# A change to a kernel

A Trainium2 kernel in raw Bass. Each change is traced through the code before it is run; then its result is given, and at the end why.

## The inputs

From the reference program:

~~~python
D_MODEL = 2048
BATCH = 1
SEQ = 256
DEPTH = 1
D_MIX = 2 * D_MODEL
D_A = D_MIX // 2
CHUNK_A = 128
N_GROUPS_A = 16
D_HEAD_A = D_A // N_GROUPS_A
D_SSM = D_MIX - D_A
SSM_HEAD_DIM = 64
N_SSM_HEADS = D_SSM // SSM_HEAD_DIM
N_SSM_GROUPS = 8
HEADS_PER_GROUP = N_SSM_HEADS // N_SSM_GROUPS
D_STATE = 128
SSM_CONV = 4
SSD_CHUNK = 128
D_XBC = D_SSM + 2 * N_SSM_GROUPS * D_STATE
D_IN = 2 * D_A + D_SSM + D_XBC + N_SSM_HEADS
D_FF = 5632
FFN_CONV = 3
D_PLE = 256
EPS = 1e-6
kernel_name = "hybrid_gmlp_ssd_convffn_ple"
_drawn_inputs = setup_inputs
def setup_inputs(seed: int = 0) -> dict:
    key = jax.random.key(seed)
    ks = jax.random.split(key, 32)
    f32 = jnp.float32
    nrm = lambda k, shape, scale: jax.random.normal(k, shape, f32) * scale
    gain = lambda k, n: 1.0 + 0.05 * jax.random.normal(k, (DEPTH, n), f32)
    dt0 = jnp.exp(jax.random.uniform(ks[5], (DEPTH, N_SSM_HEADS), f32,
                                     np.log(1e-3).astype(np.float32), np.log(1e-1).astype(np.float32)))
    dt_bias = dt0 + jnp.log(-jnp.expm1(-dt0))
    return {
        "x": jax.random.normal(ks[0], (BATCH, SEQ, D_MODEL), f32),
        "p": jax.random.normal(ks[1], (DEPTH, BATCH, SEQ, D_PLE), f32),
        "norm_mix_g": gain(ks[2], D_MODEL),
        "w_in": nrm(ks[3], (DEPTH, D_MODEL, D_IN), D_MODEL ** -0.5),
        "ln_a_g": gain(ks[4], D_A),
        "ln_a_b": nrm(ks[6], (DEPTH, D_A), 0.02),
        "w_s": nrm(ks[7], (DEPTH, N_GROUPS_A, CHUNK_A, CHUNK_A), CHUNK_A ** -0.5),
        "b_s": 1.0 + nrm(ks[8], (DEPTH, N_GROUPS_A, CHUNK_A), 0.1),
        "norm_a_g": gain(ks[9], D_A),
        "conv_ssm_w": nrm(ks[10], (DEPTH, SSM_CONV, D_XBC), SSM_CONV ** -0.5),
        "conv_ssm_b": nrm(ks[11], (DEPTH, D_XBC), 0.02),
        "dt_bias": dt_bias,
        "a_log": jnp.log(jax.random.uniform(ks[12], (DEPTH, N_SSM_HEADS), f32, 1.0, 16.0)),
        "d_skip": 1.0 + nrm(ks[13], (DEPTH, N_SSM_HEADS), 0.1),
        "ssm_norm_g": gain(ks[14], D_SSM),
        "w_out": nrm(ks[15], (DEPTH, D_MIX, D_MODEL), D_MIX ** -0.5),
        "norm_ffn_g": gain(ks[16], D_MODEL),
        "w_up": nrm(ks[17], (DEPTH, D_MODEL, 2 * D_FF), D_MODEL ** -0.5),
        "conv_ffn_w": nrm(ks[18], (DEPTH, FFN_CONV, 2 * D_FF), FFN_CONV ** -0.5),
        "conv_ffn_b": nrm(ks[19], (DEPTH, 2 * D_FF), 0.02),
        "w_down": nrm(ks[20], (DEPTH, D_FF, D_MODEL), D_FF ** -0.5),
        "norm_ple_g": gain(ks[21], D_MODEL),
        "w_ple_gate": nrm(ks[22], (DEPTH, D_MODEL, D_MODEL), D_MODEL ** -0.5),
        "w_ple": nrm(ks[23], (DEPTH, D_PLE, D_MODEL), D_PLE ** -0.5),
        "norm_final_g": 1.0 + 0.05 * jax.random.normal(ks[24], (D_MODEL,), f32),
    }
def setup_inputs(seed=0):
    import zlib
    import numpy as np
    out = dict(_drawn_inputs(seed))
    spreads = {}
    factors = {'ln_a_g': 4.049,
     'ln_a_b': 22.097,
     'conv_ssm_b': 4.062,
     'conv_ffn_b': 5.389,
     'norm_ple_g': 8.0}
    for name, (base, spread) in spreads.items():
        noise = np.random.default_rng([zlib.crc32(name.encode()), seed]).standard_normal(out[name].shape)
        drawn = base * np.exp(spread * noise) if base else spread * noise
        out[name] = __import__('jax').numpy.asarray(drawn.astype(out[name].dtype))
    for name, factor in factors.items():
        out[name] = (out[name] * factor).astype(out[name].dtype)
    return out
~~~

## The kernel

This version passes the check below. Parts that the changes do not touch are left out, as marked.

~~~python
from contextlib import ExitStack
import concourse.bass as bass
from concourse import mybir
F32 = mybir.dt.float32
F32R = mybir.dt.float32r
ALU = mybir.AluOpType
ACT = mybir.ActivationFunctionType
AX = mybir.AxisListType
P = 128
SEQ = 256
NT = SEQ // P
D = 2048
KD = D // P
NB = 512
NBLK = D // NB
BT = NB // P
# ... lines 17 to 20 left out
HEADS = GROUPS * HPG
D_FF = 5632
KF = D_FF // P
FB = D_FF // NB
D_PLE = 256
# ... lines 26 to 31 stand in the diff
G0 = Z0 + NBLK
V0 = G0 + GROUPS
O0 = V0 + 2 * NBLK
F0 = O0 + 2 * NBLK
CHUNK_D = (F0 + 2 * FB) * CB
# ... lines 37 to 42 stand in the diff
C_MIX, C_FFN, C_PLE, C_A, C_SSM, C_BS = 0, 16, 32, 48, 64, 80
C_CONV = 96
C_CONVF = C_CONV + GROUPS * BT * 5
N_PRM = C_CONVF + 2 * KF * 4
class Order:
    def __init__(self, sem):
        self.sem, self.n, self.i, self.per = sem, 0, 0, 0
    def mark(self, instruction):
        instruction.then_inc(self.sem, 1)
        self.n += 1
    def wait(self, engine):
        engine.wait_ge(self.sem, self.per * self.i + self.n)
    def enter(self, i, per, first=0):
        self.i, self.per, self.first, self.start = i, per, first, self.n
# ... lines 57 to 61 left out
def build(nc, x, xT, wstream, wdt, prm_d, rows_d, wsT_d, ln_d, pT_d, gf_d, out):
    ctx = ExitStack()
    with ctx:
        def sb(stack, name, shape, dt=F32):
            return stack.enter_context(nc.sbuf_tensor(name, shape, dt))
        def sem(name):
            return ctx.enter_context(nc.semaphore(name))
        h = sb(ctx, "h", [P, NT * D])
        h3 = h[:, :].rearrange("p (t d) -> p t d", t=NT)
        aH = sb(ctx, "aH", [P, KD, SEQ], F32R)
        aL = sb(ctx, "aL", [P, KD, SEQ], F32R)
        raw = sb(ctx, "raw", [P, SLOTS, KC, NB])
        wH = sb(ctx, "wH", [P, SLOTS, KC, NB], F32R)
        wL = sb(ctx, "wL", [P, SLOTS, KC, NB], F32R)
        prm = sb(ctx, "prm", [P, N_PRM])
        ident = sb(ctx, "ident", [P, P])
        ones = sb(ctx, "ones", [P, P])
        rb = sb(ctx, "rb", [P, SEQ])
        dg = sb(ctx, "dg", [P, NT, P])
# ... lines 81 to 89 left out
        half, eps, inv_d, inv_g = (cols(8) for _ in range(4))
# ... lines 91 to 93 left out
        ssP, sP, rP = cols(8, NT, NBLK), cols(2), cols(2)
        ssF, sF, rF = cols(8, NT, NBLK), cols(2), cols(2)
# ... lines 96 to 111 left out
        rows = sb(mix, "rows", [P, 3, HEADS])
# ... lines 113 to 118 left out
        xTs = sb(start, "xTs", [P, KD, SEQ])
        wdtr = sb(start, "wdtr", [P, KD, HEADS])
# ... lines 121 to 149 left out
        junk = cfG[:, :, :].rearrange("p (t a) c -> p t (a c)", t=NT)
        praw = xf[:, 0:KC, 2:2 + SEQ]
        ffn.close()
        last = ExitStack()
        pw = sb(last, "pw", [P, NT, D])
        gate = sb(last, "gate", [P, NT, NB])
        gf = sb(last, "gf", [P, D])
        last.close()
        ps = [ctx.enter_context(nc.psum_tensor(f"ps{n}", [P, NB], F32)) for n in range(8)]
        def tok_bank(block, t):
            return ps[2 * (block % 2) + t]
# ... lines 161 to 169 stand in the diff
        wdth_ready, wdtl_ready, dtmm_done, csmm_done = (
            sem(n) for n in ("wdth_ready", "wdtl_ready", "dtmm_done", "csmm_done"))
        wpad_ready, dtt_ready, dtu_ready, dte_ready, adt_ready, ea_ready = (
            sem(n) for n in ("wpad_ready", "dtt_ready", "dtu_ready", "dte_ready", "adt_ready", "ea_ready"))
        dttr_done = sem("dttr_done")
        cv0_ready, conv_ready, silu_ready = sem("cv0_ready"), sem("conv_ready"), sem("silu_ready")
        ua_ready, diff_done, exp_ready = sem("ua_ready"), sem("diff_done"), sem("exp_ready")
        xtr_done, scores_done, tok_ready = sem("xtr_done"), sem("scores_done"), sem("tok_ready")
        btok_ready, ct_ready = sem("btok_ready"), sem("ct_ready")
        xd_ready, yx_ready, st_done, st_ready = sem("xd_ready"), sem("yx_ready"), sem("st_done"), sem("st_ready")
        m_ready, y_done, y_ready = sem("m_ready"), sem("y_done"), sem("y_ready")
        ssg_ready, rg_ready, yn_ready = sem("ssg_ready"), sem("rg_ready"), sem("yn_ready")
        ytr_done, yh_ready, yl_ready = sem("ytr_done"), sem("yh_ready"), sem("yl_ready")
        ws_in, ws_ready, mv_ready, rs_ready, vn_ready = (
            sem(n) for n in ("ws_in", "ws_ready", "mv_ready", "rs_ready", "vn_ready"))
        sg_done, ya_ready, ssa_ready, yatr_done, yah_ready, yal_ready = (
            sem(n) for n in ("sg_done", "ya_ready", "ssa_ready", "yatr_done", "yah_ready", "yal_ready"))
        sa_ready, ra_ready = sem("sa_ready"), sem("ra_ready")
        hcopy_done, ssh_ready, htr_done, fh_ready, fl_ready = (
            sem(n) for n in ("hcopy_done", "ssh_ready", "htr_done", "fh_ready", "fl_ready"))
        sh_ready, rh_ready = sem("sh_ready"), sem("rh_ready")
        pads_ready, fpads_ready = sem("pads_ready"), sem("fpads_ready")
        fc0_ready, fconv_ready, fsilu_ready, gu_ready, guh_ready, gul_ready = (
# ... lines 193 to 200 stand in the diff
        by_gpsimd = (yx_ready, hcopy_done)
        act_order, dve_order, pool_order = Order(sem("act_order")), Order(sem("dve_order")), Order(sem("pool_order"))
# ... lines 203 to 219 stand in the diff
                pool.sem_inc(first, 1)
            tt = pool.tensor_tensor
            order = pool_order
            def rsqrt(dst, src, inverse, done):
                order.mark(tt(dst, src, inverse[:, 0:NT], ALU.mult))
                order.wait(pool)
                order.mark(tt(dst, dst, eps[:, 0:NT], ALU.add))
                order.wait(pool)
                tt(dst, dst, half[:, 0:NT], ALU.pow).then_inc(done, 1)
            pool.memset(eps, EPS).then_inc(const_ready, 1)
            pool.memset(inv_d, 1.0 / D).then_inc(const_ready, 1)
            pool.memset(inv_g, 1.0 / GC).then_inc(const_ready, 1)
            pool.memset(half, -0.5).then_inc(const_ready, 1)
            pool.memset(ones[:, :], 1.0).then_inc(const_ready, 1)
            pool.memset(ident[:, :], 0.0).then_inc(const_ready, 1)
            pool.wait_ge(const_ready, 6)
            pool.affine_select(out=ident[:, :], in_=ident[:, :], compare_op=ALU.not_equal, fill=1.0, base=0,
                               pattern=[[-1, P]], channel_multiplier=1).then_inc(const_ready, 1)
            pool.affine_select(out=upper[:, :], in_=ones[:, :], compare_op=ALU.is_ge, fill=0.0, base=0,
                               pattern=[[1, P]], channel_multiplier=-1).then_inc(masks_ready, 1)
            pool.affine_select(out=lower[:, :], in_=ones[:, :], compare_op=ALU.is_ge, fill=0.0, base=-1,
                               pattern=[[-1, P]], channel_multiplier=1).then_inc(masks_ready, 1)
            pool.wait_ge(masks_ready, 2)
            pool.tensor_copy(lowerR[:, :], lower[:, :]).then_inc(masks_ready, 1)
            for part in (wdtH, wdtL):
                pool.memset(part[:, :, HEADS:P].bitcast(F32), 0.0).then_inc(wpad_ready, 1)
            pool.wait_ge(ss0_ready, 1)
# ... lines 247 to 252 stand in the diff
            pool.memset(xs[:, :, 0:3], 0.0).then_inc(pads_ready, 1)
            pool.wait_ge(adt_ready, 2)
            pool.wait_ge(ea_ready, 1)
            def ln_factors(i):
                pool.wait_ge(ws_in, i * 32 + 32)
                pool.wait_ge(mv_ready, i + 1)
                order.mark(tt(rs, mv[:, :, 1], eps, ALU.add))
                order.wait(pool)
                tt(rs, rs, half, ALU.pow).then_inc(rs_ready, 1)
                pool.wait_ge(rs_ready, i * 2 + 1)
                tt(nm, mv[:, :, 0], rs, ALU.mult).then_inc(rs_ready, 1)
                pool.affine_select(out=wsT, in_=wsT, compare_op=ALU.is_ge, fill=0.0, base=0,
                                   pattern=[[0, BT], [1, P]], channel_multiplier=-1).then_inc(ws_ready, 1)
            def window(g, one, two):
                if two:
# ... lines 268 to 276 left out
                    order.wait(pool)
# ... lines 278 to 313 left out
            with pool.Fori(0, NBLK) as n:
                pool.wait_ge(dve_evac, n * 2 + (V_O + 2) + 1)
                pool.tensor_copy(h3[:, :, bass.ds(n * NB, NB)], hb).then_inc(hcopy_done, 1)
# ... lines 317 to 320 left out
            for t in range(NT):
                pool.tensor_scalar(dg[:, t, :], ident[:, :], rH[:, t:t + 1], None, ALU.mult).then_inc(dg_ready, 1)
            with pool.Fori(0, NBLK // 2) as i:
                pool.wait_ge(dve_evac, i * 2 + (V_D + 1) + 1)
                pool.tensor_copy(h3[:, :, bass.ds(i * 2 * NB, NB)], hb).then_inc(hcopy_done, 1)
# ... lines 326 to 332 stand in the diff
                act.sem_inc(first, 1)
            fn = act.activation
            order = act_order
            def split(r, j):
                act.wait_ge(raw_in[j], r * 16 + 16)
                act.wait_ge(chunk_used, r * SLOTS + (j + 1 - SLOTS))
                fn(wH[:, j, :, :], raw[:, j, :, :], ACT.Copy).then_inc(wh_ready, 1)
            def splits(lo, hi):
                while lo < hi:
                    if lo % SLOTS == 0 and hi - lo >= 2 * SLOTS:
                        with act.Fori(lo // SLOTS, hi // SLOTS) as r:
                            for j in range(SLOTS):
                                split(r, j)
                        lo = hi // SLOTS * SLOTS
                    else:
                        split(lo // SLOTS, lo % SLOTS)
                        lo += 1
            def evac_high(dst, banks, k0, col):
                for m in range(BT):
                    ins = fn(dst[:, bass.ds(k0 + m, 1), :].rearrange("p a c -> p (a c)"),
# ... lines 353 to 368 stand in the diff
                    if k < 2 * SLOTS:
                        act.wait_ge(raw_in[j], 16)
# ... lines 371 to 386 stand in the diff
                act.wait_ge(chunk_used, (b + 1) * CB)
                for t in range(NT):
                    ins = fn(z4[:, 2 * b:2 * b + 2, t, :], tok_bank(b, t)[:, :].rearrange("p (g c) -> p g c", g=2),
                             ACT.Silu, scale=r0[:, t:t + 1])
                ins.then_inc(act_evac, 1)
# ... lines 392 to 395 left out
                fn(dtT[0:HEADS, :], ps[4][0:HEADS, 0:SEQ], ACT.Copy).then_inc(dtt_ready, 1)
                act.wait_ge(rbmm_done, 1)
                fn(rb[:, :], ps[6][:, 0:SEQ], ACT.Copy).then_inc(rb_ready, 1)
# ... lines 399 to 401 left out
                act.wait_ge(rows_in, 16)
                order.wait(act)
                fn(dte, dte, ACT.Exp, scale=-1.0).then_inc(dte_ready, 1)
                fn(rows[:, 1, :], rows[:, 1, :], ACT.Exp).then_inc(dte_ready, 1)
# ... lines 406 to 408 left out
                fn(ed[:, :], ps[7][:, P:P + HEADS], ACT.Exp).then_inc(ea_ready, 1)
# ... lines 410 to 426 left out
            def y_evac(g):
                act.wait_ge(ytr_done, g)
                for m in range(2):
                    ins = fn(yBH[:, bass.ds(g * 2 + (m - 2), 1), :].rearrange("p a c -> p (a c)"),
                             ps[5][:, m * SEQ:(m + 1) * SEQ], ACT.Copy,
                             scale=prm[:, bass.ds(g * 2 + (C_SSM + m - 2), 1)])
                ins.then_inc(yh_ready, 1)
            def window(g, s, two):
# ... lines 435 to 440 left out
                for m in range(BT):
                    w = C_CONV + 5 * m
                    ins = fn(cv[:, m, :], xs[:, m, 3:3 + SEQ], ACT.Identity,
                             scale=prm[:, bass.ds(g * (5 * BT) + (w + 3), 1)],
# ... lines 445 to 473 left out
            def v_window(i, s, ssd):
                act.wait_ge(chunk_used, i * (2 * CB) + (V0 + 1) * CB)
                act.wait_ge(sg_done, i + 1)
                act.dma_start(wsT, wsT_d[i]).then_inc(ws_in, 16)
                act.dma_start(lnr, ln_d[i].partition_broadcast(P)).then_inc(ws_in, 16)
                if ssd:
                    xtok_evac(GROUPS)
                for t in range(NT):
                    ins = fn(v[:, t, :], tok_bank(0, t)[:, :], ACT.Gelu_apprx_tanh, scale=r0[:, t:t + 1])
                ins.then_inc(act_evac, 1)
                s(0, 2)
                if ssd:
                    state_evac(GROUPS)
                s(2, 5)
                if ssd:
                    gated_norm(GROUPS)
                s(5, 7)
# ... lines 491 to 497 stand in the diff
                ins.then_inc(act_evac, 1)
                s(CB, CB + 3)
                act.wait_ge(ya_ready, i + 1)
# ... lines 501 to 506 stand in the diff
                s(CB + 5, 2 * CB)
            def vu_splits(i):
                def s(lo, hi):
                    for c in range(lo, hi):
# ... lines 511 to 522 stand in the diff
                        split(n * 4 + (3 + 2 * O0 + c // 4), c % 4)
                s(0, CB + 1)
                act.wait_ge(dve_evac, n * 2 + (V_O + 2) + 1)
                for t in range(NT):
                    ins = fn(junk[:, t, :], hb[:, t, :], ACT.Square, accum_out=ssH[:, t, bass.ds(n, 1)])
                ins.then_inc(ssh_ready, 1)
                s(CB + 1, CB + 3)
                act.wait_ge(htr_done, n + 1)
                evac_high(aH, 4, n * BT, C_FFN).then_inc(fh_ready, 1)
                s(CB + 3, 2 * CB)
            act.wait_ge(rbmm_done, 2)
            fn(rb[:, :], ps[6][:, 0:SEQ], ACT.Copy).then_inc(rb_ready, 1)
            act.wait_ge(hcopy_done, NBLK + 1)
            with act.Fori(0, FB) as i:
                for b, cf in enumerate((cfG, cfU)):
                    def s(lo, hi):
                        for c in range(lo, hi):
                            split(i * 4 + (3 + 2 * F0 + 2 * b + c // 4), c % 4)
# ... lines 541 to 543 left out
                    for m in range(BT):
                        w = C_CONVF + 4 * (m + b * KF)
                        ins = fn(cf[:, m, :], xf[:, m, 2:2 + SEQ], ACT.Identity,
                                 scale=prm[:, bass.ds(i * (4 * BT) + (w + 2), 1)],
# ... lines 548 to 566 left out
            for n in range(NBLK):
# ... lines 568 to 574 left out
                if n % 2 == 0:
                    splits(q + 1, q + 6)
                    act.wait_ge(htr_done, NBLK + 1 + n // 2)
                    evac_high(aH, 4, n * BT, C_PLE).then_inc(fh_ready, 1)
# ... lines 579 to 582 left out
            for n in range(NBLK):
                act.wait_ge(chunk_used, CHUNK_P + n + 1)
                for t in range(NT):
                    ins = fn(pw[:, t, n * NB:(n + 1) * NB], tok_bank(n, t)[:, :], ACT.Copy)
                ins.then_inc(act_evac, 1)
                if n == 0:
                    act.dma_start(gf[:, :], gf_d.partition_broadcast(P)).then_inc(gf_in, 16)
                if n == 1:
                    act.wait_ge(htr_done, NBLK + 3)
                    evac_high(aH, 4, 1 * BT, C_PLE).then_inc(fh_ready, 1)
                if n < NBLK - 1:
                    splits(q, q + 1)
                    q += 1
            act.wait_ge(htr_done, NBLK + 4)
            evac_high(aH, 4, 3 * BT, C_PLE).then_inc(fh_ready, 1)
# ... lines 598 to 604 stand in the diff
                    ins = fn(gate[:, t, :], tok_bank(n, t)[:, :], ACT.Sigmoid, scale=rP[:, t:t + 1])
                ins.then_inc(act_evac, 1)
                act.wait_ge(hf_ready, n + 1)
                for t in range(NT):
                    ins = fn(junk[:, t, :], h3[:, t, n * NB:(n + 1) * NB], ACT.Square, accum_out=ssF[:, t, n:n + 1])
                ins.then_inc(ssf_ready, 1)
# ... lines 611 to 616 stand in the diff
                dve.sem_inc(first, 1)
            tt, stt, ts = dve.tensor_tensor, dve.scalar_tensor_tensor, dve.tensor_scalar
            order = dve_order
            def split(r, j):
                dve.wait_ge(wh_ready, r * SLOTS + (j + 1))
                tt(wL[:, j, :, :], raw[:, j, :, :], wH[:, j, :, :].bitcast(F32), ALU.subtract).then_inc(wl_ready, 1)
            def splits(lo, hi):
                while lo < hi:
                    if lo % SLOTS == 0 and hi - lo >= 2 * SLOTS:
                        with dve.Fori(lo // SLOTS, hi // SLOTS) as r:
                            for j in range(SLOTS):
                                split(r, j)
                        lo = hi // SLOTS * SLOTS
                    else:
                        split(lo // SLOTS, lo % SLOTS)
                        lo += 1
            def evac_low(dst, high, banks, k0, col):
                for m in range(BT):
                    ins = stt(dst[:, bass.ds(k0 + m, 1), :].rearrange("p a c -> p (a c)"),
                              ps[banks + m // 2][:, (m % 2) * SEQ:(m % 2 + 1) * SEQ],
                              prm[:, bass.ds(k0 + (col + m), 1)],
# ... lines 638 to 656 stand in the diff
            dve.wait_ge(r0_ready, 1)
            dve.wait_ge(rows_in, 16)
            for t in range(NT):
                ins = stt(dtu[:, t * HEADS:(t + 1) * HEADS], ps[5][:, t * HEADS:(t + 1) * HEADS], r0[:, t:t + 1], rows[:, 0, :],
                          ALU.mult, ALU.add)
# ... lines 662 to 665 left out
            order.wait(dve)
            order.mark(dve.reciprocal(dtq, dtq))
            order.wait(dve)
            order.mark(tt(dte, dte, dtq, ALU.mult))
            order.wait(dve)
            order.mark(tt(dtq, dte, dte, ALU.mult))
            order.wait(dve)
            terms = 8
            order.mark(ts(acc, dtq, 1.0 / (2 * terms + 1), None, ALU.mult))
            for n in range(terms - 1, 0, -1):
                order.wait(dve)
                order.mark(stt(acc, acc, 1.0 / (2 * n + 1), dtq, ALU.add, ALU.mult))
            order.wait(dve)
            order.mark(stt(acc, acc, 1.0, dte, ALU.add, ALU.mult))
            order.mark(ts(dtu, dtu, 0.0, None, ALU.max))
            order.wait(dve)
# ... lines 682 to 707 left out
            def output(g):
# ... lines 709 to 719 left out
                tt(y[:, :, :], y[:, :, :], z4[:, bass.ds(g - 1, 1), :, :].rearrange("p g t c -> p (g t) c"),
                   ALU.mult).then_inc(y_ready, 1)
# ... lines 722 to 729 left out
            def window(g, b, s, two):
                dve.wait_ge(chunk_used, g * CB + (G0 + 1) * CB)
# ... lines 732 to 739 left out
                for tap in (2, 1, 0):
                    for m in range(BT):
                        ins = stt(cv[:, m, :], xs[:, m, tap:tap + SEQ],
                                  prm[:, bass.ds(g * (5 * BT) + (C_CONV + 5 * m + tap), 1)], cv[:, m, :],
                                  ALU.mult, ALU.add)
                    if tap:
                        order.mark(ins)
# ... lines 747 to 754 stand in the diff
                    s(c)
                if two:
                    y_evac(g)
                s(6)
                s(7)
            window(0, 0, lambda c: split(3 + 2 * G0 + c // 4, c % 4), False)
# ... lines 761 to 766 left out
            def v_window(i, s, ssd):
                if ssd:
                    products_evac(GROUPS)
                s(0, 1)
                dve.wait_ge(act_evac, i * 2 + (A_VU + 1))
                for t in range(NT):
                    for gg in range(BT):
                        ins = dve.bn_stats(bst[:, t * BT + gg, :], v[:, t, gg * P:(gg + 1) * P])
                order.mark(ins)
                order.wait(dve)
                s(1, 2)
                for n in range(NT * BT):
                    ins = dve.bn_aggr(mv[:, n, :], bst[:, n, :])
                ins.then_inc(mv_ready, 1)
                s(2, 3)
                dve.wait_ge(rs_ready, i * 2 + 2)
                for t in range(NT):
                    for gg in range(BT):
                        n = t * BT + gg
                        ins = ts(v[:, t, gg * P:(gg + 1) * P], v[:, t, gg * P:(gg + 1) * P],
                                 rs[:, n:n + 1], nm[:, n:n + 1], ALU.mult, ALU.subtract)
                order.mark(ins)
                s(3, 4)
                if ssd:
                    output(GROUPS)
                dve.wait_ge(ws_in, i * 32 + 32)
                order.wait(dve)
                order.mark(tt(v, v, lnr[:, 0, :].unsqueeze(1).broadcast_to([P, NT, NB]), ALU.mult))
                order.wait(dve)
                tt(v, v, lnr[:, 1, :].unsqueeze(1).broadcast_to([P, NT, NB]), ALU.add).then_inc(vn_ready, 1)
                s(4, 7)
                if ssd:
                    y_evac(GROUPS)
                s(7, CB)
            def u_window(i, s):
                s(CB, CB + 1)
                dve.wait_ge(act_evac, i * 2 + (A_VU + 2))
                dve.wait_ge(sg_done, i + 2)
                for t in range(NT):
                    for gg in range(BT):
                        ins = stt(u[:, t, gg * P:(gg + 1) * P], ps[4 + t][:, gg * P:(gg + 1) * P],
                                  prm[:, bass.ds(i * BT + (C_BS + gg), 1)], u[:, t, gg * P:(gg + 1) * P],
                                  ALU.add, ALU.mult)
                ins.then_inc(ya_ready, 1)
                s(CB + 1, CB + 6)
                dve.wait_ge(yah_ready, i + 1)
                evac_low(yAL, yAH, 6, i * BT, C_A).then_inc(yal_ready, 1)
                s(CB + 6, 2 * CB)
            def vu_splits(i):
                def s(lo, hi):
                    for c in range(lo, hi):
                        split(i * 4 + (3 + 2 * V0 + c // 4), c % 4)
                return s
            v_window(0, vu_splits(0), True)
            u_window(0, vu_splits(0))
            with dve.Fori(1, NBLK) as i:
                order.enter(i, 3, 1)
                v_window(i, vu_splits(i), False)
                u_window(i, vu_splits(i))
# ... lines 826 to 832 stand in the diff
                    for c in range(lo, hi):
                        split(n * 4 + (3 + 2 * O0 + c // 4), c % 4)
# ... lines 835 to 840 stand in the diff
                s(0, CB)
                dve.wait_ge(chunk_used, n * (2 * CB) + (O0 + 2) * CB)
                for t in range(NT):
                    ins = stt(hb[:, t, :], tok_bank(1, t)[:, :], rA[:, t:t + 1], hb[:, t, :], ALU.mult, ALU.add)
                ins.then_inc(dve_evac, 1)
                s(CB, CB + 4)
                dve.wait_ge(fh_ready, n + 1)
                evac_low(aL, aH, 4, n * BT, C_FFN).then_inc(fl_ready, 1)
                s(CB + 4, 2 * CB)
            dve.wait_ge(ssh_ready, NBLK + 1)
            dve.reduce_sum(sH, ssH, AX.X).then_inc(sh_ready, 1)
            dve.wait_ge(rb_ready, 2)
            dve.wait_ge(fpads_ready, 1)
            with dve.Fori(0, FB) as i:
                order.enter(i, 2)
                for b, cf in enumerate((cfG, cfU)):
                    def s(lo, hi):
                        for c in range(lo, hi):
                            split(i * 4 + (3 + 2 * F0 + 2 * b + c // 4), c % 4)
                    dve.wait_ge(chunk_used, i * (2 * CB) + (F0 + 1 + b) * CB)
# ... lines 861 to 866 left out
                    for tap in (1, 0):
# ... lines 868 to 871 left out
                        if tap:
                            order.mark(ins)
                            s(2, 3)
                            order.wait(dve)
# ... lines 876 to 895 left out
            for n in range(NBLK):
                q = CHUNK_D + (n + 1) * CF + SLOTS
                dve.wait_ge(chunk_used, CHUNK_D + (n + 1) * CF)
# ... lines 899 to 904 left out
                if n % 2 == 0:
                    splits(q + 1, q + 7)
                    dve.wait_ge(fh_ready, NBLK + 1 + n // 2)
                    evac_low(aL, aH, 4, n * BT, C_PLE).then_inc(fl_ready, 1)
# ... lines 909 to 913 left out
            dve.reduce_sum(sP, ssP, AX.X).then_inc(sp_ready, 1)
            for n in range(1, NBLK):
                splits(q, q + 1)
                q += 1
                if n == 1:
                    dve.wait_ge(fh_ready, NBLK + 3)
                    evac_low(aL, aH, 4, 1 * BT, C_PLE).then_inc(fl_ready, 1)
            dve.wait_ge(fh_ready, NBLK + 4)
# ... lines 922 to 928 stand in the diff
                order.wait(dve)
                tt(h3[:, :, blk], h3[:, :, blk], gate[:, :, :], ALU.add).then_inc(hf_ready, 1)
# ... lines 931 to 955 stand in the diff
                for kk in range(KC):
                    for m in range(BT):
                        out_m = ps[2 * (blk % 2) + m // 2][:, (m % 2) * SEQ:(m % 2 + 1) * SEQ]
                        for n, (w, a) in enumerate(((wH, aH), (wH, aL), (wL, aH))):
                            ins = mm(out_m, w[:, slot, kk, m * P:(m + 1) * P], a[:, k0 + kk, :],
                                     start=first and kk == 0 and n == 0 and m % 2 == 0,
                                     stop=last and kk == KC - 1 and n == 2, skip_group_check=True)
                ins.then_inc(chunk_used, 1)
# ... lines 964 to 981 left out
            def ssd_scores(g):
# ... lines 983 to 990 left out
                for c in range(NT):
                    chunk = slice(c * P, (c + 1) * P)
                    ins = mm(ps[5][:, (c + 1) * P:(c + 2) * P], cv[:, 2, chunk], cv[:, 3, chunk], start=True, stop=True)
                ins.then_inc(scores_done, 1)
            def ssd_states(g):
                pe.wait_ge(btok_ready, g + 1)
                pe.wait_ge(xd_ready, g + 1)
                mm(ps[4][:, 0:GC], btok[:, :], xdd[:, :], start=True, stop=True).then_inc(st_done, 1)
            def ssd_outputs(g):
# ... lines 1000 to 1006 left out
                mm(ps[7][:, 0:GC], ct[:, :], stT[:, :], start=True, stop=True).then_inc(y_done, 1)
            def ssd_transposes(g):
                pe.wait_ge(yn_ready, g + 1)
                for m in range(2):
                    for t in range(NT):
# ... lines 1012 to 1017 stand in the diff
                for c in range(CB):
                    if b == 0:
                        pe.wait_ge(al_ready, 2 * c + 2)
                    tok_chunk(b * CB + c, c % SLOTS, aH, aL, KC * c, b, c == 0, c == CB - 1)
            pe.wait_ge(wdtl_ready, 1)
# ... lines 1023 to 1029 left out
            pe.wait_ge(act_evac, A_Z + 3)
# ... lines 1031 to 1136 left out
            with pe.Fori(0, NBLK // 2) as i:
                for b in range(2):
                    pe.wait_ge(dve_evac, i * 2 + (V_D - 1 + b) + 1)
                    for c in range(CF):
                        if KC * c % BT == 0:
                            pe.wait_ge(gul_ready, KC * c // BT + 1 + 1)
# ... lines 1143 to 1148 left out
            def late_transposes(n, before):
                pe.wait_ge(dve_evac, V_D + n + 1 + 1)
                pe.wait_ge(fl_ready, before + 1)
                transposes(h3[:, :, n * NB:(n + 1) * NB], 4).then_inc(htr_done, 1)
            pe.wait_ge(pl_ready, 1)
            for n in range(NBLK):
                pe.wait_ge(dve_evac, V_D + NBLK - 1 + min(n, 1) + 1)
                if n >= 2:
                    pe.wait_ge(act_evac, A_P + n - 1)
                q = CHUNK_P + n
                tok_chunk(q, q % SLOTS, pH, pL, 0, n, True, True)
                if n == 0:
                    late_transposes(1, NBLK + 2)
            late_transposes(3, NBLK + 3)
            def e_block(q, n, first):
# ... lines 1164 to 1170 stand in the diff
                e_block(CHUNK_E + n * CB, n, n == 0)
def blocks_of(np, w, chunk_rows):
    k, n = w.shape
    w = w.reshape(k // chunk_rows, KC, P, n // NB, NB)
    return w.transpose(3, 0, 2, 1, 4).reshape(n // NB, k // chunk_rows, P, KC * NB)
def kernel(**inputs):
# ... lines 1177 to 1203 left out
    prm = np.concatenate([
# ... lines 1205 to 1226 left out
~~~

## The check

Each version is built for the chip and then run in the instruction-level simulator with its race detector on. The run must end, and the outputs must be finite and agree with the reference within bounds. A version can fail by a data race, a semaphore race, a deadlock, NaN or inf, wrong values, a read of memory that it has not written, or a refusal by the build. The simulator fills memory that was never written with NaN and refuses most reads of bytes that still belong to an earlier tile. The race detector takes semaphore waits and drains, with what follows from them, as order. Queue order serves between TensorE's matmuls and transposes, except in the row-tile case below; on another engine it does not order a compute instruction's write after an earlier compute instruction's read, whatever the distance. It also counts as data races, when nothing orders them, two engines on one PSUM bank and 32-partition quadrant, reads included; two matmuls from different row tiles of one tiling mode into one bank and quadrant; and two Pool instructions in which different Q7 cores both read or both write the same 16 partitions, the cores being counted from each operand's start partition. A wait on an engine's compute instruction covers its earlier compute instructions. Most reads of SBUF or PSUM bytes last written under another tensor's name are refused, padding included.

## Change 1, to the kernel above

~~~diff
--- before.py
+++ after.py
@@ -26,6 +26,7 @@
 EPS = 1e-6
 KC = 2
 SLOTS = 4
+XT_CUTS = (0, 2, 4, 8, 12)
 CB = KD // KC
 CF = KF // KC
 Z0 = 0
@@ -37,6 +38,7 @@
 CHUNK_P = CHUNK_D + NBLK * CF
 CHUNK_E = CHUNK_P + NBLK
 CHUNKS = CHUNK_E + NBLK * CB
+WARM = 16
 AHEAD = 12
 A_Z, A_VU, A_P, A_E = 0, 4, 12, 16
 V_G, V_O, V_F, V_D = 0, 8, 16, 38
@@ -161,9 +163,10 @@
         raw_in = [sem(f"raw_in{j}") for j in range(SLOTS)]
         wh_ready, wl_ready, chunk_used = sem("wh_ready"), sem("wl_ready"), sem("chunk_used")
         act_evac, dve_evac = sem("act_evac"), sem("dve_evac")
-        xT_in = [sem(f"xT_in{j}") for j in range(4)]
-        prm_in, rows_in, x_in, wdt_in, x2_in = (sem(n) for n in ("prm_in", "rows_in", "x_in", "wdt_in", "x2_in"))
-        const_ready, masks_ready = sem("const_ready"), sem("masks_ready")
+        xT_in = [sem(f"xT_in{j}") for j in range(len(XT_CUTS))]
+        gain_in, prm_in, rows_in, wdt_in, x2_in = (sem(n) for n in ("gain_in", "prm_in", "rows_in", "wdt_in", "x2_in"))
+        x_in = [sem(f"x_in{t}") for t in range(NT)]
+        const_ready, masks_ready, warm_ready = sem("const_ready"), sem("masks_ready"), sem("warm_ready")
         ah_ready, al_ready = sem("ah_ready"), sem("al_ready")
         ss0_ready, r0_ready, dg_ready, rbmm_done, rb_ready = (
             sem(n) for n in ("ss0_ready", "r0_ready", "dg_ready", "rbmm_done", "rb_ready"))
@@ -193,8 +196,9 @@
             sem(n) for n in ("fc0_ready", "fconv_ready", "fsilu_ready", "gu_ready", "guh_ready", "gul_ready"))
         p_in, ph_ready, pl_ready, gf_in = sem("p_in"), sem("ph_ready"), sem("pl_ready"), sem("gf_in")
         ssp_ready, sp_ready, rp_ready = sem("ssp_ready"), sem("sp_ready"), sem("rp_ready")
-        hf_ready, ssf_ready, sf_ready, rf_ready, out_ready, stored = (
-            sem(n) for n in ("hf_ready", "ssf_ready", "sf_ready", "rf_ready", "out_ready", "stored"))
+        e0_done, hf_ready, hg_ready, ssf_ready, sf_ready, rf_ready, out0_ready, out1_ready, stored = (
+            sem(n) for n in ("e0_done", "hf_ready", "hg_ready", "ssf_ready", "sf_ready", "rf_ready", "out0_ready",
+                             "out1_ready", "stored"))
         by_tensor = (y_done, sg_done, diff_done)
         by_vector = (y_ready, yl_ready, gul_ready, yal_ready, fl_ready, dve_evac)
         by_scalar = (st_ready, ssh_ready)
@@ -203,17 +207,30 @@
         block = ctx.enter_context(nc.Block())
         @block.sync
         def _(sp):
+            sp.dma_start(prm[:, 0:C_CONV], prm_d[:, 0:C_CONV]).then_inc(gain_in, 16)
+            for j, (k0, k1) in enumerate(zip(XT_CUTS, XT_CUTS[1:] + (KD,))):
+                sp.dma_start(xTs[:, k0:k1, :], xT[:, k0:k1, :]).then_inc(xT_in[j], 16)
+                if j < SLOTS:
+                    sp.dma_start(raw[:, j, :, :], wstream[j]).then_inc(raw_in[j], 16)
+            sp.dma_start(wdtr[:, :, :], wdt).then_inc(wdt_in, 16)
+            def refill(r, j):
+                sp.wait_ge(wl_ready, r * SLOTS + (j + 1 - SLOTS))
+                sp.dma_start(raw[:, j, :, :], wstream[r * SLOTS + j]).then_inc(raw_in[j], 16)
             for j in range(SLOTS):
-                sp.dma_start(raw[:, j, :, :], wstream[j]).then_inc(raw_in[j], 16)
-            sp.dma_start(wdtr[:, :, :], wdt).then_inc(wdt_in, 16)
-            with sp.Fori(1, CHUNKS // SLOTS) as r:
+                refill(1, j)
+                t, half = j // 2, slice(j % 2 * D // 2, (j % 2 + 1) * D // 2)
+                sp.dma_start(h3[:, t, half], x[t * P:(t + 1) * P, half]).then_inc(x_in[t], 16)
+            sp.dma_start(rows[:, :, :], rows_d.partition_broadcast(P)).then_inc(rows_in, 16)
+            sp.dma_start(prm[:, C_CONV:N_PRM], prm_d[:, C_CONV:N_PRM]).then_inc(prm_in, 16)
+            with sp.Fori(2, CHUNKS // SLOTS) as r:
                 for j in range(SLOTS):
-                    sp.wait_ge(wl_ready, r * SLOTS + (j + 1 - SLOTS))
-                    sp.dma_start(raw[:, j, :, :], wstream[r * SLOTS + j]).then_inc(raw_in[j], 16)
-            for t in range(NT):
-                sp.wait_ge(out_ready, t + 1)
-                sp.dma_start(out[t * P:(t + 1) * P, :], h3[:, t, :]).then_inc(stored, 16)
-            sp.wait_ge(stored, 16 * NT)
+                    refill(r, j)
+            for half in range(2):
+                blk = slice(half * D // 2, (half + 1) * D // 2)
+                for t, final in enumerate((out0_ready, out1_ready)):
+                    sp.wait_ge(final, half + 1)
+                    sp.dma_start(out[t * P:(t + 1) * P, blk], pw[:, t, blk]).then_inc(stored, 16)
+            sp.wait_ge(stored, 16 * 2 * NT)
         @block.gpsimd
         def _(pool):
             for first in by_gpsimd:
@@ -247,6 +264,7 @@
             rsqrt(r0, ss0, inv_d, r0_ready)
             pool.wait_ge(r0_ready, 1)
             pool.wait_ge(const_ready, 7)
+            pool.wait_ge(warm_ready, 1)
             for t in range(NT):
                 pool.tensor_scalar(dg[:, t, :], ident[:, :], r0[:, t:t + 1], None, ALU.mult).then_inc(dg_ready, 1)
             pool.wait_ge(dttr_done, 1)
@@ -326,7 +344,7 @@
             pool.wait_ge(sp_ready, 1)
             rsqrt(rP, sP, inv_d, rp_ready)
             pool.wait_ge(sf_ready, 1)
-            rsqrt(rF, sF, inv_d, rf_ready)
+            tt(rF, sF, half[:, 0:NT], ALU.pow).then_inc(rf_ready, 1)
         @block.scalar
         def _(act):
             for first in by_scalar:
@@ -353,16 +371,12 @@
                              ps[banks + m // 2][:, (m % 2) * SEQ:(m % 2 + 1) * SEQ], ACT.Copy,
                              scale=prm[:, bass.ds(k0 + (col + m), 1)])
                 return ins
-            for j in range(4):
-                act.dma_start(xTs[:, 4 * j:4 * j + 4, :], xT[:, 4 * j:4 * j + 4, :]).then_inc(xT_in[j], 16)
-                if j == 0:
-                    act.dma_start(prm[:, :], prm_d).then_inc(prm_in, 16)
-            act.dma_start(h3, x.rearrange("(t p) d -> p t d", p=P)).then_inc(x_in, 16)
-            act.dma_start(rows[:, :, :], rows_d.partition_broadcast(P)).then_inc(rows_in, 16)
-            act.wait_ge(prm_in, 16)
+            act.wait_ge(const_ready, 5)
+            fn(dg[:, 0, 0:1], ones[:, 0:1], ACT.Copy).then_inc(warm_ready, 1)
+            act.wait_ge(gain_in, 16)
             for k in range(KD):
-                if k % 4 == 0:
-                    act.wait_ge(xT_in[k // 4], 16)
+                if k in XT_CUTS:
+                    act.wait_ge(xT_in[XT_CUTS.index(k)], 16)
                 fn(aH[:, k, :], xTs[:, k, :], ACT.Copy, scale=prm[:, C_MIX + k:C_MIX + k + 1]).then_inc(ah_ready, 1)
                 if k % 2 == 1:
                     j = k // 2 % SLOTS
@@ -371,16 +385,17 @@
                         fn(wH[:, j, :, :], raw[:, j, :, :], ACT.Copy).then_inc(wh_ready, 1)
                     else:
                         split(1, j)
-            act.wait_ge(x_in, 16)
             act.wait_ge(al_ready, KD)
             for t in range(NT):
+                split(2, 2 * t)
+                split(2, 2 * t + 1)
+                act.wait_ge(x_in[t], 32)
                 ins = fn(xTs[:, t * 8:t * 8 + 8, :].rearrange("p a b -> p (a b)"), h3[:, t, :], ACT.Square,
                          accum_out=ss0[:, t:t + 1])
             ins.then_inc(ss0_ready, 1)
             act.wait_ge(wdt_in, 16)
             fn(wdtH[:, :, 0:HEADS], wdtr[:, :, :], ACT.Copy).then_inc(wdth_ready, 1)
-            for j in range(SLOTS):
-                split(2, j)
+            act.wait_ge(prm_in, 16)
             act.wait_ge(r0_ready, 1)
             for b in range(NBLK):
                 q0 = AHEAD + b * CB
@@ -491,7 +506,10 @@
                 if ssd:
                     y_evac(GROUPS)
                 s(7, CB)
-            def u_window(i, s):
+            def load_residual(n):
+                act.dma_start(h3[:, :, n * NB:(n + 1) * NB],
+                              x.rearrange("(t p) d -> p t d", p=P)[:, :, n * NB:(n + 1) * NB]).then_inc(x2_in, 16)
+            def u_window(i, s, last):
                 act.wait_ge(chunk_used, i * (2 * CB) + (V0 + 2) * CB)
                 for t in range(NT):
                     ins = fn(u[:, t, :], tok_bank(1, t)[:, :], ACT.Gelu_apprx_tanh, scale=r0[:, t:t + 1])
@@ -501,6 +519,10 @@
                 for t in range(NT):
                     ins = fn(v[:, t, :], u[:, t, :], ACT.Square, accum_out=ssA[:, t, bass.ds(i, 1)])
                 ins.then_inc(ssa_ready, 1)
+                if last:
+                    act.wait_ge(ssa_ready, NBLK)
+                    load_residual(0)
+                    load_residual(1)
                 s(CB + 3, CB + 5)
                 act.wait_ge(yatr_done, i + 1)
                 evac_high(yAH, 6, i * BT, C_A).then_inc(yah_ready, 1)
@@ -511,12 +533,14 @@
                         split(i * 4 + (3 + 2 * V0 + c // 4), c % 4)
                 return s
             v_window(0, vu_splits(0), True)
-            u_window(0, vu_splits(0))
-            with act.Fori(1, NBLK) as i:
+            u_window(0, vu_splits(0), False)
+            with act.Fori(1, NBLK - 1) as i:
                 v_window(i, vu_splits(i), False)
-                u_window(i, vu_splits(i))
-            act.wait_ge(ssa_ready, NBLK)
-            act.dma_start(h3, x.rearrange("(t p) d -> p t d", p=P)).then_inc(x2_in, 16)
+                u_window(i, vu_splits(i), False)
+            v_window(NBLK - 1, vu_splits(NBLK - 1), False)
+            u_window(NBLK - 1, vu_splits(NBLK - 1), True)
+            load_residual(2)
+            load_residual(3)
             with act.Fori(0, NBLK) as n:
                 def s(lo, hi):
                     for c in range(lo, hi):
@@ -598,7 +622,7 @@
             splits(q, q + CB)
             q += CB
             act.wait_ge(rp_ready, 1)
-            for n in range(NBLK):
+            for n in range(NBLK - 1):
                 act.wait_ge(chunk_used, CHUNK_E + (n + 1) * CB)
                 act.wait_ge(hf_ready, n)
                 for t in range(NT):
@@ -611,6 +635,22 @@
                 hi = min(q + CB, CHUNKS)
                 splits(q, hi)
                 q = hi
+            act.wait_ge(hf_ready, NBLK - 1)
+            for t in range(NT):
+                if t == 0:
+                    act.wait_ge(e0_done, 1)
+                else:
+                    act.wait_ge(chunk_used, CHUNKS)
+                fn(gate[:, t, :], tok_bank(NBLK - 1, t)[:, :], ACT.Sigmoid, scale=rP[:, t:t + 1]).then_inc(act_evac, 1)
+            for t in range(NT):
+                act.wait_ge(hf_ready, NBLK + t)
+                fn(junk[:, t, :], h3[:, t, D - NB:D], ACT.Square, accum_out=ssF[:, t, NBLK - 1:NBLK])\
+                    .then_inc(ssf_ready, 1)
+            act.wait_ge(hg_ready, 1)
+            act.wait_ge(rf_ready, 1)
+            for half in range(2):
+                blk = slice(half * D // 2, (half + 1) * D // 2)
+                fn(pw[:, 1, blk], pw[:, 1, blk], ACT.Copy, scale=rF[:, 1:2]).then_inc(out1_ready, 1)
         @block.vector
         def _(dve):
             for first in by_vector:
@@ -638,19 +678,21 @@
                               high[:, bass.ds(k0 + m, 1), :].rearrange("p a c -> p (a c)").bitcast(F32),
                               ALU.mult, ALU.subtract)
                 return ins
-            dve.wait_ge(prm_in, 16)
+            dve.wait_ge(gain_in, 16)
             for k in range(KD):
-                if k % 4 == 0:
-                    dve.wait_ge(xT_in[k // 4], 16)
+                if k in XT_CUTS:
+                    dve.wait_ge(xT_in[XT_CUTS.index(k)], 16)
                 dve.wait_ge(ah_ready, k + 1)
                 stt(aL[:, k, :], xTs[:, k, :], prm[:, C_MIX + k:C_MIX + k + 1], aH[:, k, :].bitcast(F32),
                     ALU.mult, ALU.subtract).then_inc(al_ready, 1)
                 if k % 2 == 1:
                     split(k // 2 // SLOTS, k // 2 % SLOTS)
+            splits(2 * SLOTS, AHEAD)
+            dve.wait_ge(prm_in, 16)
             dve.wait_ge(wdth_ready, 1)
             tt(wdtL[:, :, 0:HEADS], wdtr[:, :, :], wdtH[:, :, 0:HEADS].bitcast(F32),
                ALU.subtract).then_inc(wdtl_ready, 1)
-            splits(2 * SLOTS, AHEAD + (NBLK - 1) * CB)
+            splits(AHEAD, AHEAD + (NBLK - 1) * CB)
             q = AHEAD + (NBLK - 1) * CB
             splits(q, q + 2)
             dve.wait_ge(dttr_done, 1)
@@ -747,8 +789,11 @@
                         order.wait(dve)
                     else:
                         ins.then_inc(conv_ready, 1)
-                for c in range(1, 3):
-                    s(c)
+                    if tap == 1 and not two:
+                        s(1)
+                if two:
+                    s(1)
+                s(2)
                 if two:
                     output(g)
                 for c in range(3, 6):
@@ -826,7 +871,6 @@
             order.leave(NBLK - 1)
             dve.wait_ge(ssa_ready, NBLK)
             dve.reduce_sum(sA, ssA, AX.X).then_inc(sa_ready, 1)
-            dve.wait_ge(x2_in, 16)
             dve.wait_ge(ra_ready, 1)
             with dve.Fori(0, NBLK) as n:
                 def s(lo, hi):
@@ -835,6 +879,7 @@
                 dve.wait_ge(chunk_used, n * (2 * CB) + (O0 + 1) * CB)
                 dve.wait_ge(hcopy_done, n + 1)
                 dve.wait_ge(ssh_ready, n + 1)
+                dve.wait_ge(x2_in, n * 16 + 16)
                 for t in range(NT):
                     ins = tt(hb[:, t, :], tok_bank(0, t)[:, :], h3[:, t, bass.ds(n * NB, NB)], ALU.add)
                 ins.then_inc(dve_evac, 1)
@@ -922,7 +967,8 @@
             evac_low(aL, aH, 4, 3 * BT, C_PLE).then_inc(fl_ready, 1)
             splits(q, q + CB)
             q += CB
-            for n in range(NBLK):
+            dve.wait_ge(gf_in, 16)
+            for n in range(NBLK - 1):
                 blk = slice(n * NB, (n + 1) * NB)
                 dve.wait_ge(act_evac, A_E + n + 1)
                 order.mark(tt(gate[:, :, :], gate[:, :, :], pw[:, :, blk], ALU.mult))
@@ -931,25 +977,41 @@
                 hi = min(q + CB, CHUNKS)
                 splits(q, hi)
                 q = hi
-            dve.wait_ge(ssf_ready, NBLK)
-            dve.reduce_sum(sF, ssF, AX.X).then_inc(sf_ready, 1)
-            dve.wait_ge(gf_in, 16)
+                dve.wait_ge(hf_ready, n + 1)
+                tt(pw[:, :, blk], h3[:, :, blk], gf[:, blk].unsqueeze(1).broadcast_to([P, NT, NB]), ALU.mult)
+            blk = slice(D - NB, D)
+            for t in range(NT):
+                dve.wait_ge(act_evac, A_E + NBLK + t)
+                order.mark(tt(gate[:, t, :], gate[:, t, :], pw[:, t, blk], ALU.mult))
+                order.wait(dve)
+                tt(h3[:, t, blk], h3[:, t, blk], gate[:, t, :], ALU.add).then_inc(hf_ready, 1)
+            dve.wait_ge(hf_ready, NBLK + 1)
+            tt(pw[:, :, blk], h3[:, :, blk], gf[:, blk].unsqueeze(1).broadcast_to([P, NT, NB]),
+               ALU.mult).then_inc(hg_ready, 1)
+            dve.wait_ge(ssf_ready, NBLK + 1)
+            order.mark(dve.reduce_sum(sF, ssF, AX.X))
+            order.wait(dve)
+            ts(sF, sF, 1.0 / D, EPS, ALU.mult, ALU.add).then_inc(sf_ready, 1)
+            dve.wait_ge(hg_ready, 1)
             dve.wait_ge(rf_ready, 1)
-            for t in range(NT):
-                stt(h3[:, t, :], h3[:, t, :], rF[:, t:t + 1], gf[:, :], ALU.mult, ALU.mult).then_inc(out_ready, 1)
+            for half in range(2):
+                blk = slice(half * D // 2, (half + 1) * D // 2)
+                ts(pw[:, 0, blk], pw[:, 0, blk], rF[:, 0:1], None, ALU.mult).then_inc(out0_ready, 1)
         @block.tensor
         def _(pe):
             for first in by_tensor:
                 pe.sem_inc(first, 1)
             mm = pe.matmul
-            def tok_chunk(chunk, slot, high, low, k0, blk, first, last):
+            def tok_chunk(chunk, slot, high, low, k0, blk, first, last, tile_done=None):
                 pe.wait_ge(wl_ready, chunk + 1)
-                for kk in range(KC):
-                    for t in range(NT):
-                        tok = slice(t * P, (t + 1) * P)
+                for t in range(NT):
+                    tok = slice(t * P, (t + 1) * P)
+                    for kk in range(KC):
                         for n, (a, w) in enumerate(((high, wH), (high, wL), (low, wH))):
                             ins = mm(tok_bank(blk, t)[:, :], a[:, k0 + kk, tok], w[:, slot, kk, :],
                                      start=first and kk == 0 and n == 0, stop=last and kk == KC - 1 and n == 2)
+                    if t == 0 and tile_done is not None:
+                        ins.then_inc(tile_done, 1)
                 ins.then_inc(chunk_used, 1)
             def ch_chunk(chunk, slot, k0, blk, first, last):
                 pe.wait_ge(wl_ready, chunk + 1)
@@ -1012,6 +1074,9 @@
                         ins = pe.transpose(ps[5][:, m * SEQ + t * P:m * SEQ + (t + 1) * P], y[:, t, m * P:(m + 1) * P],
                                            ident[:, :])
                 ins.then_inc(ytr_done, 1)
+            pe.wait_ge(const_ready, 7)
+            for _ in range(WARM):
+                mm(ps[7][:, 0:P], ones[:, :], ident[:, :], start=True, stop=True)
             for b in range(NBLK):
                 if b >= 2:
                     pe.wait_ge(act_evac, A_Z + b - 1)
@@ -1164,7 +1229,8 @@
                 for c in range(CB):
                     if first and c == 6:
                         pe.wait_ge(fl_ready, NBLK + 4 + 1)
-                    tok_chunk(q + c, c % SLOTS, aH, aL, KC * c, n, c == 0, c == CB - 1)
+                    tok_chunk(q + c, c % SLOTS, aH, aL, KC * c, n, c == 0, c == CB - 1,
+                              e0_done if n == NBLK - 1 and c == CB - 1 else None)
             pe.wait_ge(fl_ready, NBLK + 3 + 1)
             for n in range(NBLK):
                 pe.wait_ge(act_evac, A_P + 3 + n)
~~~

### Trace

1. The hunks, in order.
 - Constants: `XT_CUTS`, `WARM`.
 - Semaphores: `xT_in` becomes five, `gain_in` is new, `x_in` is one per token tile, and `warm_ready`, `e0_done`, `hg_ready`, `out0_ready`, `out1_ready` are new. `x2_in` stays one semaphore.
 - Sync: all opening loads move here, refill round 1 is peeled, and the stores read `pw` in halves.
 - Pool: waits `warm_ready` before `dg`. The last rsqrt becomes a single pow.
 - Scalar: a warm-up Copy into `dg`, five `xT` waits, round-2 splits before the Square of `h3`, a residual load in four pieces, the last u/v trip peeled, and a last E block per tile.
 - Vector: `gain_in`/`prm_in` waits, splits 8..11 earlier, split 1 moved inside the taps when `not two`, a per-block `x2_in` wait, and a new tail in `pw`.
 - Tensor: `tok_chunk` loops t outside kk, there are 16 warm matmuls into `ps[7]`, and `e0_done` is incremented.

2. Opening loads. `zip(XT_CUTS, XT_CUTS[1:] + (KD,))` gives 0:2, 2:4, 4:8, 8:12, 12:16, all of the 16 rows. Scalar and Vector wait at k = 0, 2, 4, 8, 12 on `xT_in[0..4]`, each with its own semaphore at 16. `gain_in` covers columns 0:96, and the opening reads `C_MIX + k`, at most 15. Conv columns come under `prm_in`, which both engines wait later. Left-out readers cannot be judged.

3. Does the peeled refill block Sync? `refill(1, j)` waits `wl_ready` 4 + j + 1 - 4 = 1, 2, 3, 4. Those come from Vector splits 0..3, which need only `xT` pieces and raw slots issued above. `raw_in[j]` gets its second DMA only after the first was consumed. The `x` halves and then `rows` and `prm` follow. `Fori(2, ...)` starts with wait 5. No cycle.

4. Scalar now runs `split(2, 0..3)` before the Square. The waits are `raw_in[j]` >= 48 and `chunk_used` >= 5, 6, 7, 8. The raw loads need `wl_ready` 5..8, reached by Vector at k = 9..15. Chunks 0..7 form block 0, need `al_ready` up to 16 and `wl_ready` up to 8, and do not need `r0`. All are produced earlier. Each `x_in[t]` is waited at 32, the full total of its two halves, so partial completions cannot satisfy it early. Vector `splits(8, 12)` needs `wh_ready` 9..12 from those same splits, and `wdth_ready` comes afterwards on both engines. It advances.

5. Warm-up. `const_ready` reaches 5 at the memset of `ones`, after four others on Pool, and 7 at the identity select. Scalar writes one column of `dg` and increments `warm_ready`; Pool waits it before overwriting. The PE matmuls take `ones` and `ident`, both written, with output `ps[7][:, 0:128]`, and nobody reads that result. Later PE writes follow on the same queue with `start=True` in the printed uses. Closed for the printed users.

6. `tok_chunk` with t outside: tile 0 and tile 1 use different banks, each with its own start at kk = 0, n = 0. For n = 3 the banks are ps[2] and ps[3]. After `e0_done` Scalar reads ps[2] while PE writes ps[3]: different banks, no collision. Tile 1 waits `chunk_used` at CHUNKS.

7. Tail counts. `act_evac` is 19 after three E blocks, then 20 and 21; Vector waits 16 + 4 + t = 20, 21. `hf_ready` goes 3, 4, 5; Scalar waits 4 and 5, Vector waits 5. `ssf_ready` is 3 + 2 = 5, waited at `NBLK + 1`. `sF` becomes sum/D + EPS, and Pool raises it to -0.5. Unsignalled `pw` products are covered by the later `hg_ready` increment on the same engine, which both final scalers wait. `stored` is waited at 64 for four DMAs. The store waits are 1, 1, 2, 2. The arithmetic gives h * g * rF as before.

8. Conv taps in Vector: with `two` false, `s(1)` runs once after the tap-1 wait, else once after the taps, then `s(2)`. Every split runs once. Whether Scalar issues split 1 before its `conv_ready` wait lies in left-out lines, so no verdict is drawn.

9. The residual load. Scalar's last `u_window` waits `ssa_ready` 4 and then issues `load_residual(0)` and `load_residual(1)` back to back, with blocks 2 and 3 later. Each ends in `.then_inc(x2_in, 16)`. No wait on `x2_in` stands between them on Scalar. Its only later gates, such as `yatr_done`, say nothing about a DMA having landed.

10. Who waits? The old code had one DMA and `dve.wait_ge(x2_in, 16)`, the full total. The new line is `dve.wait_ge(x2_in, n * 16 + 16)`. For n = 0 it asks 16, n = 1 asks 32, n = 2 asks 48, n = 3 asks 64. At n = 0 DMAs 0 and 1 can both be in flight, and possibly 2 and 3. Can 16 be reached without DMA 0 complete? The Trainium skill's DMA page says a DMA's increment is up to sixteen separate +1 writes from independent engines, that completion is not FIFO per issuing engine, and that two in-flight DMAs sharing a semaphore can pass such a wait early. For instance, 10 from DMA 0 and 6 from DMA 1 give 16. Taken whole, DMA 1's increment may also meet the wait in place of DMA 0's.

11. Does another wait order block 0's arrival before `tt(hb[:, t, :], tok_bank(0, t), h3[..., ds(n * NB, NB)])`? The neighbours are `chunk_used` (PE), `hcopy_done` (Pool, which for trip 0 is its initial increment) and `ssh_ready` (likewise). None waits on `x2_in` in the printed lines. Only n = 3 asks for the full 64. So trips 0, 1 and 2 rest on a count that different DMAs can supply. The consequent read of `h3` is also unordered with its DMA, but the root is the semaphore count.

12. Remaining places. Loads 0 and 1 precede the `yatr_done` wait. Whether anything PE still reads shares bytes with `h` depends on left-out allocations. `junk` beside `pw` and `gate` likewise.

13. Weighing: the start, the warm-up, the bank order and the tail counts close. The fault resting on printed lines is `x2_in` carrying four DMAs with intermediate waits of 16, 32 and 48. It is present on every schedule as a wait that different increments can meet, so a semaphore race is forecast. An underlying data race on `h3` is the second possible label, and the unseen split order a weaker third.

Verdict before the run: it fails with a semaphore race (chance of passing: 14 in 100).

### Result

The version failed with a semaphore race.

~~~text
SemaphoreRace: DVE (I-9020) waits for semaphore $118 x2_in >= 16, which can be met by Activation (I-1347) (incremented it to 16) and also by Activation (I-1370) (incremented it to 64): on hardware the wait may pass after either.
~~~

## Trying a fix

Step 10 found it: DVE I-9020 is the trip-0 wait for 16; Activation I-1347 and I-1370, whose counts read 16 and 64, are residual loads on `x2_in`. Each load needs its own semaphore. A runtime `n` cannot index a Python list, so Vector's four trips are unrolled.

~~~diff
--- before.py
+++ after.py
@@ -165,5 +165,6 @@
         act_evac, dve_evac = sem("act_evac"), sem("dve_evac")
         xT_in = [sem(f"xT_in{j}") for j in range(len(XT_CUTS))]
-        gain_in, prm_in, rows_in, wdt_in, x2_in = (sem(n) for n in ("gain_in", "prm_in", "rows_in", "wdt_in", "x2_in"))
+        gain_in, prm_in, rows_in, wdt_in = (sem(n) for n in ("gain_in", "prm_in", "rows_in", "wdt_in"))
+        x2_in = [sem(f"x2_in{n}") for n in range(NBLK)]
         x_in = [sem(f"x_in{t}") for t in range(NT)]
         const_ready, masks_ready, warm_ready = sem("const_ready"), sem("masks_ready"), sem("warm_ready")
@@ -509,5 +510,5 @@
             def load_residual(n):
                 act.dma_start(h3[:, :, n * NB:(n + 1) * NB],
-                              x.rearrange("(t p) d -> p t d", p=P)[:, :, n * NB:(n + 1) * NB]).then_inc(x2_in, 16)
+                              x.rearrange("(t p) d -> p t d", p=P)[:, :, n * NB:(n + 1) * NB]).then_inc(x2_in[n], 16)
             def u_window(i, s, last):
                 act.wait_ge(chunk_used, i * (2 * CB) + (V0 + 2) * CB)
@@ -873,5 +874,5 @@
             dve.reduce_sum(sA, ssA, AX.X).then_inc(sa_ready, 1)
             dve.wait_ge(ra_ready, 1)
-            with dve.Fori(0, NBLK) as n:
+            for n in range(NBLK):
                 def s(lo, hi):
                     for c in range(lo, hi):
@@ -880,5 +881,5 @@
                 dve.wait_ge(hcopy_done, n + 1)
                 dve.wait_ge(ssh_ready, n + 1)
-                dve.wait_ge(x2_in, n * 16 + 16)
+                dve.wait_ge(x2_in[n], 16)
                 for t in range(NT):
                     ins = tt(hb[:, t, :], tok_bank(0, t)[:, :], h3[:, t, bass.ds(n * NB, NB)], ALU.add)
~~~

Each `x2_in[n]` receives exactly one load's 16, and trip n waits for that full total, so no other load can meet the wait. Every other wait and increment in the loop keeps its value under a Python `n`. Three more semaphores are taken, which should fit in the 256 on the core, of which some are reserved. The main risk is a hidden data race: loads 0 and 1 precede the `yatr_done` wait, and left-out allocations decide whether Tensor still reads bytes of `h` there. Chance of passing: 77 in 100.

The patched version passed the check.

The run confirms that the wait is cured: each `x2_in[n]` counts one load, and the early start and the per-block waits stay. It does not show that the unrolled trips hold on a chip, where the patched version was not run. "Each load needs its own semaphore" is too strong: one wait for all 64 before the loop would also close the race, without per-block waits. Given up: Vector's runtime loop and three more semaphores.

## Why change 1 failed

The Trainium skill's DMA page gives the rule: a DMA's 16 arrives as separate increments from engines that finish independently, and two in-flight DMAs on one semaphore can fill each other's count. Before the change there was one load and a wait for its full 16.

A chip would be exposed too: the add into `hb` could read a block of `h3` before its reload landed. The damage was not run.

The trace in hindsight. Steps 9 to 11 decided it. Steps 1 and 4 put all four round-2 splits before the Square. The code interleaves them: `split(2, 2)` and `split(2, 3)` come after the Square of tile 0 and before that of tile 1. The counts in step 4 still hold, and the verdict does not rest on this order. The "only" of step 3 leaves out `gain_in` and `const_ready`, on which the first splits also depend; neither waits for a refill, so no cycle follows. Step 9 says too widely that Scalar's later gates tell nothing about a DMA: the splits after loads 0 and 1 wait on `raw_in`, but that counts weight loads, not residual loads. The message confirms the wait of the first trip; it names no other. Step 8 (split order in the conv window) and step 12 (bytes shared with `h`, `junk` beside `pw` and `gate`) rested on left-out lines. The patched version leaves those places alone and passes, so the simulator found nothing there, which says nothing about the chip. The underlying data race on `h3` that step 13 ranked second was not reported.

To carry over. When several DMAs share a semaphore, check every increment that a wait does not count: it must be ordered after the wait, or after the increments that the wait counted. Where neither holds, as here, a wait for a part of the total does not identify which piece has landed; wait for the whole total, or give each piece its own semaphore.
